# A change to a kernel

A Trainium2 kernel in raw Bass. Each change is traced through the code before it is run; then its result is given, and at the end why.

## The inputs

From the reference program:

~~~python
D_MODEL = 1024
BATCH = 1
SEQ = 512
DEPTH = 2
N_MIXERS = 2
N_RET_LAYERS = (DEPTH + 1) // 2
N_CONV_LAYERS = DEPTH // 2
RET_HEADS = 4
RET_DK = 256
RET_DV = 512
RET_QK = RET_HEADS * RET_DK
RET_V = RET_HEADS * RET_DV
RET_IN = 2 * RET_QK + 2 * RET_V
RET_CHUNK = 128
ROPE_BASE = 10000.0
CONV_WIDTH = 31
MOE_GROUPS = 4
MOE_EXPERTS_PER_GROUP = 8
MOE_EXPERTS = MOE_GROUPS * MOE_EXPERTS_PER_GROUP
MOE_TOPK = 2
MOE_FF = 512
MOE_BLOCK = 128
NORM_EPS = 1e-6
kernel_name = "hybrid_retention_conformer_hmoe"
_drawn_inputs = setup_inputs
def setup_inputs(seed: int = 0) -> dict:
    key = jax.random.key(seed)
    ks = iter(jax.random.split(key, 32))
    D = D_MODEL
    f32 = jnp.float32
    def nrm(shape, scale):
        return jax.random.normal(next(ks), shape, f32) * scale
    x = jax.random.normal(next(ks), (BATCH, SEQ, D), f32)
    offs = jax.random.randint(next(ks), (BATCH, 1), 0, 1024, dtype=jnp.int32)
    positions = (jnp.arange(SEQ, dtype=jnp.int32)[None, :] + offs).astype(jnp.int32)
    return {
        "x": x,
        "positions": positions,
        "norm_mix_g": 1.0 + nrm((DEPTH, D), 0.01),
        "norm_ffn_g": 1.0 + nrm((DEPTH, D), 0.01),
        "ret_w_in": nrm((N_RET_LAYERS, D, RET_IN), D ** -0.5),
        "ret_head_g": 1.0 + nrm((N_RET_LAYERS, RET_V), 0.01),
        "ret_w_out": nrm((N_RET_LAYERS, RET_V, D), RET_V ** -0.5),
        "conv_w_pw1": nrm((N_CONV_LAYERS, D, 2 * D), D ** -0.5),
        "conv_b_pw1": nrm((N_CONV_LAYERS, 2 * D), 0.01),
        "conv_w_dw": nrm((N_CONV_LAYERS, CONV_WIDTH, D), CONV_WIDTH ** -0.5),
        "conv_b_dw": nrm((N_CONV_LAYERS, D), 0.01),
        "conv_ln_g": 1.0 + nrm((N_CONV_LAYERS, D), 0.01),
        "conv_ln_b": nrm((N_CONV_LAYERS, D), 0.01),
        "conv_w_pw2": nrm((N_CONV_LAYERS, D, D), D ** -0.5),
        "conv_b_pw2": nrm((N_CONV_LAYERS, D), 0.01),
        "moe_w_rg": nrm((DEPTH, D, MOE_GROUPS), D ** -0.5),
        "moe_b_rg": nrm((DEPTH, MOE_GROUPS), 0.01),
        "moe_w_re": nrm((DEPTH, D, MOE_EXPERTS), D ** -0.5),
        "moe_b_re": nrm((DEPTH, MOE_EXPERTS), 0.01),
        "moe_w_gate": nrm((DEPTH, MOE_EXPERTS, D, MOE_FF), D ** -0.5),
        "moe_w_up": nrm((DEPTH, MOE_EXPERTS, D, MOE_FF), D ** -0.5),
        "moe_w_down": nrm((DEPTH, MOE_EXPERTS, MOE_FF, D), MOE_FF ** -0.5),
        "final_norm_g": 1.0 + nrm((D,), 0.01),
    }
def setup_inputs(seed=0):
    import zlib
    import numpy as np
    out = dict(_drawn_inputs(seed))
    spreads = {}
    factors = {'ret_head_g': 12.794,
     'conv_b_pw1': 3.908,
     'conv_b_dw': 3.539,
     'conv_ln_g': 33.315,
     'conv_ln_b': 32.31,
     'conv_b_pw2': 21.432,
     'moe_b_rg': 15.118,
     'final_norm_g': 32.057,
     'norm_ffn_g': 5.572,
     'moe_b_re': 4.593}
    for name, (base, spread) in spreads.items():
        noise = np.random.default_rng([zlib.crc32(name.encode()), seed]).standard_normal(out[name].shape)
        drawn = base * np.exp(spread * noise) if base else spread * noise
        out[name] = jnp.asarray(drawn.astype(out[name].dtype))
    for name, factor in factors.items():
        out[name] = (out[name] * factor).astype(out[name].dtype)
    return out
~~~

## The kernel

This version passes the check below. Parts that the changes do not touch are left out, as marked.

~~~python
from contextlib import ExitStack
import numpy as np
import concourse.bass as bass
from concourse import mybir
ALU = mybir.AluOpType
ACT = mybir.ActivationFunctionType
F32 = mybir.dt.float32
F32R = mybir.dt.float32r
I32 = mybir.dt.int32
U32 = mybir.dt.uint32
AX = mybir.AxisListType.X
P = 128
S = 512
D = 1024
NT = S // P
KT = D // P
HEADS, DK, DV = 4, 256, 512
QK, RV = HEADS * DK, HEADS * DV
WIDTH = 31
PAD = WIDTH - 1
NG, NPG = 4, 8
NE = NG * NPG
FF = 512
NL = 2
EPS = 1e-6
BLK = 32
QW = D // 4
GRP = 8
NBLK = 72
BIG = 1.0e6
FAR = 1.0e30
SLOT = 4096
NSLOT = 6
NWT = 4
TILES = 8
C_ID, C_TRI, C_ONE, C_IOTA, C_MOD = 0, 128, 256, 384, 456
C_INV, C_QOFF, C_REV4, C_REV32, C_A = 584, 585, 586, 590, 622
C_EYE, C_HALVES, NCONST = 630, 662, 698
G_MIX, G_FFN, G_HEAD, B_PW1, B_DW, LN_G, LN_B, W_DW = 0, 16, 32, 48, 64, 72, 80, 88
G_ROWS = W_DW + KT * WIDTH
NPAR = G_ROWS + NL * KT
DEPTH = 3
LOOPED = NE // DEPTH * DEPTH
SPARE = 3 * DEPTH
ROUNDS = 2
HELD = (15, 13)
DVE_HOT = 5
DIAGS = 16
TWO_PI = 6.283185307179586
PI = 3.1415925
ROUND = 12582912.0
TURN = (6.28125, 0.0019350051879882812, 3.0199159819567e-07)
class Link:
    def __init__(self, eng, sem):
        self.eng, self.sem, self.n = eng, sem, 0
    def sent(self, ins):
        ins.then_inc(self.sem, 1)
        self.n = self.n + 1
    def wait(self):
        self.eng.wait_ge(self.sem, self.n)
    def done(self, ins):
        self.sent(ins)
        self.wait()
def program(nc, x_in, pos_in, const_in, decay_in, par_in, w_qk, w_v, w_g, w_out, w_pw1, w_pw2, b_pw2,
            w_router, b_router, w_gu0, w_gu1, w_down, g_final, tok_in, out):
    with ExitStack() as ctx:
        def sb(name, shape, dt=F32):
            return ctx.enter_context(nc.sbuf_tensor(name, shape, dt))
        def sem(name):
            return ctx.enter_context(nc.semaphore(name))
        def sems(name, n):
            return [sem(f"{name}{i}") for i in range(n)]
        def next_tensor():
            return -(-nc.sbuf_base // 32) * 32
        ps = ctx.enter_context(nc.psum_tensor("ps", [P, 8, 512], F32))
# ... lines 76 to 88 left out
        trig = sb("trig", [P, 2, S])
# ... lines 90 to 109 left out
        def over(name, shape, under, words):
            return nc.alloc_sbuf_tensor_at(name, shape, F32R, offset=under + 4 * words)
# ... lines 112 to 121 left out
        y_hi = over("y_hi", [P, QW], area_c_at, route_at)
        y_lo = over("y_lo", [P, QW], area_c_at, route_at + QW)
        slot_tok = over("slot_tok", [P, S], area_c_at, route_at + 2 * QW)
        ident = const[:, C_ID:C_ID + P]
        ones = const[:, C_ONE:C_ONE + P]
        eps = small[:, 0:1]
        ss = small[:, 4:8]
        rt = small[:, 8:12]
        rstd = small[:, 12:16]
# ... lines 131 to 134 left out
        xn = area_a[:, :].rearrange("p (i d) -> p i d", i=NT)
# ... lines 136 to 164 left out
        group_hot = room[:, 1768:1784].rearrange("p (i g) -> p i g", i=NT)
        pick, best, second, gate = (room[:, 1784 + 4 * n:1788 + 4 * n] for n in range(4))
        slot_of, first_slot = room[:, 1800:1808], room[:, 1808:1816]
        coef = coef_r[:, :, :].bitcast(F32)
        ranki, blki = room[:, 1816:1824].bitcast(I32), room[:, 1824:1832].bitcast(I32)
        count, blocks, upto = room[:, 1832:1864].bitcast(I32), room[:, 1864:1896], room[:, 1896:1928]
        places = [ring[:, n, :] for n in range(NSLOT)] + \
            [area_c[:, 0:SLOT], area_b[:, 0:SLOT], hT[:, :, :].rearrange("p k s -> p (k s)"), spare[:, :]]
        gfin = bias_2[:, :]
        hot_blocks = bias_2[:, S:S + (8 - DVE_HOT) * NBLK].rearrange("p (j b) -> p j b", b=NBLK)
        tok_number = trig[:, 0, :]
        slot_loaded = sems("slot_loaded", 3 * DEPTH + 1)
        x_loaded = sems("x_loaded", NT)
        const_loaded = sem("const_loaded")
        first_loaded = sem("first_loaded")
        decay_loaded = sem("decay_loaded")
        par_loaded = sem("par_loaded")
        router_loaded = sem("router_loaded")
        pos_loaded = sem("pos_loaded")
        gfin_loaded = sem("gfin_loaded")
        out_stored = sem("out_stored")
        dve_link = sem("dve_link")
        act_link = sem("act_link")
        root_ready = sem("root_ready")
        x_root_ready, x_scale_ready = sem("x_root_ready"), sem("x_scale_ready")
        xn_ready = sem("xn_ready")
        hT_mm = sem("hT_mm")
        hT_even = sem("hT_even")
        hT_odd = sem("hT_odd")
        hi_ready, lo_ready, tile_used = sem("hi_ready"), sem("lo_ready"), sem("tile_used")
        hThi_ready, hTlo_ready, oTlo_ready = sem("hThi_ready"), sem("hTlo_ready"), sem("oTlo_ready")
        combined = sem("combined")
        cum_ready = sem("cum_ready")
        idx_mm = sem("idx_mm")
        rstd_ready = sem("rstd_ready")
        slots_spread = sem("slots_spread")
        slots_hot = sem("slots_hot")
        rank_mm = sem("rank_mm")
        onehot_ready = sem("onehot_ready")
        logit_mm = sem("logit_mm")
        logitT_mm = sem("logitT_mm")
        logitT_ready = sem("logitT_ready")
# ... lines 207 to 209 left out
        rot_ready, sT_ready, on_ready, x_added = (
            sem(n) for n in ("rot_ready", "sT_ready", "on_ready", "x_added"))
# ... lines 212 to 224 left out
        def both(name):
            return sems(name, NL)
# ... lines 227 to 230 left out
        tok_loaded, slot_known, tok_hot, y_split, y_rounded, first_mm, second_mm, added = (
            both(n) for n in ("tok_loaded", "slot_known", "tok_hot", "y_split", "y_rounded", "first_mm", "second_mm", "added"))
# ... lines 233 to 236 left out
        def expert_base(l, s):
            return after_ret[s] + l * (16 * loads_of[s] + in_conv[s])
# ... lines 239 to 243 left out
        def diagonal(c, n):
            return diag[:, c, n, :] if n < DIAGS else diag_more[:, (n - DIAGS) * KT + c, :]
        def tile_column(output, k):
            return (k % 4) * D + (k // 4) * 512 if output else k * 512
        A, B = 0, 4
        block = ctx.enter_context(nc.Block())
        @block.sync
        def _(sp):
            def load_slot(s, w):
                sp.dma_start(places[s], w).then_inc(slot_loaded[s], 16)
# ... lines 254 to 269 left out
            def load_first(s, l):
                w, e = first_in[s]
                load_slot(s, w[l, e])
# ... lines 273 to 282 left out
            def first_experts(l, tiles):
                for s, (w, e) in enumerate(first_in[:6]):
                    if s < 4:
                        sp.wait_ge(lo_ready, tiles[s])
                    elif s == 4:
                        sp.wait_ge(tile_used, NWT + tiles[4])
                    load_slot(s, w[l, e])
# ... lines 290 to 361 left out
            for i in range(NT):
                sp.wait_ge(xn_ready, 4 * 3 + i + 1)
                sp.dma_start(out[i * P:(i + 1) * P, :], xn[:, i, :]).then_inc(out_stored, 16)
            sp.wait_ge(out_stored, 16 * NT)
        @block.gpsimd
        def _(pool):
            def split_lo(n, place, s, at):
                pool.wait_ge(hi_ready, n + 1)
                nc.gpsimd.tensor_tensor(w_lo[:, place, :], ring[:, s, at:at + 512],
                                        w_hi[:, place, :].bitcast(F32), ALU.subtract).then_inc(lo_ready, 1)
            with pool.Fori(0, HEADS) as h:
                for s in range(4):
                    for k in range(TILES):
                        split_lo(4 * TILES * h + (s * TILES + k), k % NWT, s, tile_column(s == 3, k))
            for l in range(NL):
                if l == 1:
                    for n in range(pw1_tiles + 2 * TILES):
                        split_lo(ret_tiles + n, n % NWT, n // TILES % 4, tile_column(False, n % TILES))
                pool.wait_ge(first_known[l], 1)
                for j in range(DVE_HOT, 8):
                    nc.gpsimd.tensor_scalar(hot_blocks[:, j - DVE_HOT, :], const[:, C_IOTA:C_IOTA + NBLK],
                                            first_slot[:, j:j + 1], None, ALU.is_equal).then_inc(pool_hot, 1)
                for j in range(DVE_HOT, 8):
                    pool.wait_ge(pool_hot, l * (8 - DVE_HOT) + (j - DVE_HOT + 1))
                    nc.gpsimd.tensor_tensor(
                        block_hot_r[:, :, j, :],
                        hot_blocks[:, j - DVE_HOT:j - DVE_HOT + 1, :].to_broadcast([P, 3, NBLK]),
                        coef[:, :, j:j + 1].to_broadcast([P, 3, NBLK]), ALU.mult).then_inc(spread_pool[l], 1)
                pool.wait_ge(idx_ready[l], 1)
                pool.wait_ge(tok_loaded[l], 16)
                total = pool.value_load(cum[0:1, NE:NE + 1], min_val=NE, max_val=NBLK - 1)
                with pool.Fori(0, total) as t:
                    pool.wait_ge(tok_hot[l], t + 1)
                    pool.nop(nofuse=True)
                    pool.tensor_copy(slot_now[:, :], slots[:, bass.ds(t, 1)]).then_inc(slot_known[l], 1)
                    pool.wait_ge(slot_known[l], t + 1)
                    pool.wait_ge(second_mm[l], t + 1)
                    pool.nop(nofuse=True)
                    nc.gpsimd.tensor_scalar(slot_tok[:, :], tok_number, slot_now[:, 0:1], None,
                                            ALU.is_equal).then_inc(tok_hot[l], 1)
        @block.scalar
        def _(act):
            link = Link(act, act_link)
            def norm_roots(n, x_ready):
                for i in range(NT):
                    x_ready(i)
                    link.done(nc.scalar.activation(xn[:, i, :], x[:, i, :], ACT.Square, accum_out=ss[:, i:i + 1]))
                    nc.scalar.activation(rt[:, i:i + 1], ss[:, i:i + 1], ACT.Sqrt, bias=eps,
                                         scale=1.0 / D).then_inc(root_ready, 1)
            def split_hi(n, place, s, at):
                act.wait_ge(tile_used, n + 1)
                nc.scalar.copy(w_hi[:, place, :], ring[:, s, at:at + 512]).then_inc(hi_ready, 1)
            def norm_hi(n, m, gain, tiles=range(KT)):
                for k in tiles:
                    act.wait_ge(hT_mm, KT * n + k + 1)
                    nc.scalar.activation(hT_hi[:, k, :], ps[:, k, :], ACT.Copy,
                                         scale=par[:, gain + k:gain + k + 1]).then_inc(hThi_ready, 1)
            def first_half(added, count):
                for i in range(NT):
                    act.wait_ge(added, count + i + 1)
                    link.sent(nc.scalar.activation(area_a[:, i * 512:(i + 1) * 512], x[:, i, 0:512], ACT.Square,
                                                   accum_out=ss_first[:, i:i + 1]))
                link.wait()
                link.done(nc.scalar.activation(ss_bias, ss_first, ACT.Identity, bias=eps, scale=1.0 / D))
            def turned_x(n, added, count):
                def turned(k):
                    act.wait_ge(hT_mm, KT * n + k + 1)
                    nc.scalar.copy(hT[:, k, :], ps[:, k, :]).then_inc(hT_even, 1)
                def second_half(i):
                    act.wait_ge(added, count + i + 1)
                    link.sent(nc.scalar.activation(area_a[:, 2048 + i * 512:2048 + (i + 1) * 512], x[:, i, 512:D],
                                                   ACT.Square, accum_out=ss[:, i:i + 1]))
                def root(i):
                    nc.scalar.activation(rt[:, i:i + 1], ss[:, i:i + 1], ACT.Sqrt, bias=ss_bias[:, i:i + 1],
                                         scale=1.0 / D).then_inc(root_ready, 1)
# ... lines 437 to 449 left out
            def expert_norm(l):
                nc.scalar.activation(small[:, 40:41], small[:, 0:1], ACT.Exp)
                act.wait_ge(rstd_ready, l + 1)
                for i in range(NT):
                    nc.scalar.activation(xn[:, i, :], x[:, i, :], ACT.Copy, scale=rstd[:, i:i + 1]) \
                        .then_inc(xn_ready, 1)
            def expert_blocks(l):
                act.wait_ge(exp_arg[l], 1)
                nc.scalar.activation(group_exp, group_exp, ACT.Exp).then_inc(exp_ready[l], 1)
                act.wait_ge(exp_arg[l], 2)
                nc.scalar.activation(expert_exp, expert_exp, ACT.Exp).then_inc(exp_ready[l], 1)
                act.wait_ge(slots_hot, l + 1)
                nc.scalar.copy(slot_hot_r[:, :, :].rearrange("p j (g s) -> p j g s", g=4),
                               hgT[:, :, :].unsqueeze(2).to_broadcast([P, 8, 4, BLK])).then_inc(slots_spread, 1)
                act.wait_ge(cum_ready, l + 1)
                total = act.value_load(cum[0:1, NE:NE + 1], min_val=NE, max_val=NBLK - 1)
                act.wait_ge(idx_ready[l], 1)
                with act.Fori(0, total) as t:
                    act.wait_ge(gu_mm[l], t + 1)
                    nc.scalar.activation(sg_e[:, :], ps[:, 2, 0:P], ACT.Silu).then_inc(silu_ready[l], 1)
                    act.wait_ge(y_mm[l], t + 1)
                    act.wait_ge(second_mm[l], t + 1)
                    nc.scalar.activation(y_hi[:, :], ps[:, 3, P:P + QW], ACT.Copy,
                                         scale=slots[:, bass.ds(t + NBLK, 1)]).then_inc(y_rounded[l], 1)
# ... lines 474 to 479 left out
                def split(s, first, last):
                    for k in range(first, last):
                        split_hi(4 * TILES * h + (s * TILES + k), k % NWT, s, tile_column(s == 3, k))
# ... lines 483 to 537 left out
            def split_conv(first, last):
                for n in range(first, last):
                    if n % TILES == 0:
                        s = n // TILES % 4
                        act.wait_ge(slot_loaded[s], expert_base(1, s) - in_conv[s] + (16 if n < pw1_tiles else 32))
                    split_hi(ret_tiles + n, n % NWT, n // TILES % 4, tile_column(False, n % TILES))
            split_conv(0, 2)
            nc.scalar.activation(small[:, 40:41], small[:, 0:1], ACT.Sqrt)
            norm_roots(1, lambda i: act.wait_ge(combined, i + 1))
            norm_hi(2, 1, G_MIX + KT, range(0, KT // 2))
            split_conv(2, NWT)
# ... lines 549 to 568 left out
            for c in range(4):
                act.wait_ge(shifted, c + 1)
                nc.scalar.activation(z_squares[:, c, :], z[:, c, :], ACT.Square).then_inc(squared, 1)
            act.wait_ge(conv_mm, 2)
            for c in (4, 5):
                nc.scalar.activation(z[:, c, :], ps[:, c, :], ACT.Identity,
                                     bias=par[:, B_DW + c:B_DW + c + 1]).then_inc(z_ready, 1)
            for c in (4, 5):
                act.wait_ge(z_ready, c + 1)
                nc.scalar.activation(z_squares[:, c, :], z[:, c, :], ACT.Square).then_inc(squared, 1)
            nc.scalar.activation(small[:, 40:41], small[:, 0:1], ACT.Sqrt)
            act.wait_ge(var_ready, 1)
# ... lines 581 to 588 left out
                act.wait_ge(zh_ready, k + 1)
                nc.scalar.copy(hT_hi[:, k, :], z[:, k, :]).then_inc(hThi_ready, 1)
            split_conv(pw1_tiles + NWT, pw1_tiles + 2 * TILES)
            nc.scalar.activation(small[:, 40:41], small[:, 0:1], ACT.Sqrt)
            first_half(x2_added, 0)
            turned_x(3, x2_added, NT)
            expert_norm(1)
            expert_blocks(1)
            nc.scalar.activation(small[:, 40:41], small[:, 0:1], ACT.Sqrt)
            norm_roots(3, lambda i: act.wait_ge(combined, NT + i + 1))
        @block.tensor
        def _(pe):
            def turn_norm(n):
                for i in range(NT):
                    pe.wait_ge(xn_ready, 4 * (n - 1) + i + 1)
                    for k in range(KT):
                        last = nc.tensor.transpose(ps[:, k, i * P:(i + 1) * P], xn[:, i, k * P:(k + 1) * P], ident)
                        if i == NT - 1:
                            last.then_inc(hT_mm, 1)
            def turn_x(added, count):
                for k in range(KT):
                    for i in range(NT):
                        if k == 0:
                            pe.wait_ge(added, count - NT)
                        elif k == KT // 2:
                            pe.wait_ge(added, count - NT + i + 1)
                        last = nc.tensor.transpose(ps[:, k, i * P:(i + 1) * P], x[:, i, k * P:(k + 1) * P], ident)
                    last.then_inc(hT_mm, 1)
            def stay_awake(bank, times):
                for _ in range(times):
                    nc.tensor.matmul(ps[:, bank, :], ident, const[:, 0:512], start=True, stop=True)
            def three(at, lhs, rhs, start, stop):
                nc.tensor.matmul(at, lhs[0], rhs[0], start=start, stop=False)
                nc.tensor.matmul(at, lhs[0], rhs[1], start=False, stop=False)
                return nc.tensor.matmul(at, lhs[1], rhs[0], start=False, stop=stop)
            def product(number, bank, weights_stand, operand=None, begin=True, last=True, tiles=range(TILES),
                        split=None, turned=None, done=None):
                tokens = operand or (hT_hi, hT_lo)
                for k in tiles:
                    w = (w_hi[:, k % NWT, :], w_lo[:, k % NWT, :])
                    pe.wait_ge(lo_ready, number(k) + 1)
                    if split is not None:
                        pe.wait_ge(hThi_ready, split[0] + k + 1)
                        pe.wait_ge(hTlo_ready, split[0] + k + 1)
                    if turned is not None:
                        pe.wait_ge(oT_ready, turned + (k + 1))
                        pe.wait_ge(oTlo_ready, turned + (k + 1))
                    row = k % 4 if operand else k
                    for m in range(4):
                        if split is not None and k == tiles[0] and 0 < m < split[1]:
                            pe.wait_ge(hTlo_ready, split[0] + m + 1)
                        cols = slice(m * P, (m + 1) * P)
                        start, stop = begin and k == tiles[0], last and k == tiles[-1]
                        if weights_stand:
                            ins = three(ps[:, bank + m, :], [t[:, cols] for t in w], [t[:, row, :] for t in tokens],
                                        start, stop)
                        else:
                            ins = three(ps[:, bank + m, :], [t[:, row, cols] for t in tokens], w, start, stop)
                        if done is not None and k == tiles[-1] and m < 3:
                            ins.then_inc(done, 1)
                    ins.then_inc(tile_used, 1)
            def pick_rows(l, t):
                pe.wait_ge(rows_known[l], t + 1)
                if not (isinstance(t, int) and t == 0):
                    pe.wait_ge(staged[l], t)
                for i in range(NT):
                    for g in range(4):
                        last = nc.tensor.matmul(ps[32 * g:32 * g + 32, 0, 0:QW], block_rows[:, i, :],
                                                xn[:, i, g * QW:(g + 1) * QW],
                                                start=(i == 0), stop=(i == NT - 1), tile_position=(0, 32 * g))
                last.then_inc(pick_mm[l], 1)
            def route(l):
                for k in range(KT):
                    pe.wait_ge(hT_odd if k % 2 else hT_even, 4 * l + k // 2 + 1)
                    at = 64 * (k % 2)
                    last = nc.tensor.matmul(ps[at:at + NG + NE, 0, :], wr[:, l, k, :], hT[:, k, :],
                                            start=(k < 2), stop=(k >= KT - 2), tile_position=(0, at))
                last.then_inc(logitT_mm, 1)
                pe.wait_ge(logitT_ready, l + 1)
                for i in range(NT):
                    last = nc.tensor.matmul(ps[:, 1, i * 64:i * 64 + NG + NE], logitsT[:, i * P:(i + 1) * P],
                                            const[0:64 + NG + NE, C_HALVES:C_HALVES + NG + NE], start=True, stop=True)
                last.then_inc(logit_mm, 1)
                stay_awake(4, 6)
                pe.wait_ge(onehot_ready, l + 1)
                nc.tensor.matmul(ps[:, 5, 0:9 * NE], counting[:, 0, :], onehot_r[:, :], start=True, stop=False)
                for j in range(8):
                    last = nc.tensor.matmul(
                        ps[:, 5, (j + 1) * NE:9 * NE].rearrange("p (r e) -> p r e", e=NE), counting[:, 1, :],
                        onehot_r[:, j * NE:(j + 1) * NE].unsqueeze(1).to_broadcast([P, 8 - j, NE]),
                        start=False, stop=(j == 7))
                last.then_inc(rank_mm, 1)
                stay_awake(4, 4)
                for i in range(NT):
                    pe.wait_ge(xn_ready, 4 * (2 * l) + i + 1)
                pick_rows(l, 0)
                pe.wait_ge(cum_ready, l + 1)
                after_first = pe.value_load(cum[0:1, 1:2], min_val=1, max_val=NBLK - 1)
                pe.wait_ge(slots_spread, l + 1)
                for j in range(8):
                    if j < DVE_HOT:
                        pe.wait_ge(spread_ready[l], j + 1)
                    else:
                        pe.wait_ge(spread_pool[l], j + 1 - DVE_HOT)
                    last = nc.tensor.matmul(ps[:, 1, 0:3 * NBLK].rearrange("p (q b) -> p q b", q=3), slot_hot_r[:, j, :],
                                            block_hot_r[:, :, j, :], start=(j == 0), stop=(j == 7))
                last.then_inc(idx_mm, 1)
                return after_first
            def put_rows(half, bank, done):
                for i in range(2):
                    cols = slice((2 * half + i) * P, (2 * half + i + 1) * P)
                    for n, part in enumerate((y_hi, y_lo)):
                        for g in range(4):
                            rows = slice(32 * g, 32 * g + 32)
                            last = nc.tensor.matmul(ps[:, bank + g, i * QW:(i + 1) * QW], slot_tok[rows, cols],
                                                    part[rows, :], start=(i == 0 and n == 0), stop=(i == 1 and n == 1),
                                                    tile_position=(32 * g, 0))
                last.then_inc(done, 1)
            def one_block(l, t, turns, s_gu0, s_gu1, s_down):
                gate_up = [places[s].rearrange("p (k w f) -> p k w f", k=KT // 2, w=2) for s in (s_gu0, s_gu1)]
                down = places[s_down].rearrange("p (k d) -> p k d", k=4)
                pe.wait_ge(hgT_ready[l], t + 1)
                for n, (s, done) in enumerate(((s_gu0, gu_half), (s_gu1, gu_mm))):
                    pe.wait_ge(slot_loaded[s], 16 * turns[n] + (expert_base(l, s) + 16))
                    for k in range(KT // 2):
                        for g in range(4):
                            last = nc.tensor.matmul(ps[32 * g:32 * g + 32, 2, 0:256], hgT[:, n * (KT // 2) + k, :],
                                                    gate_up[n][:, k, :, g * P:(g + 1) * P],
                                                    start=(n == 0 and k == 0), stop=(n == 1 and k == KT // 2 - 1),
                                                    tile_position=(0, 32 * g))
                    last.then_inc(done[l], 1)
                    if n == 0:
                        pe.wait_ge(y_split[l], t + 1)
                        pe.wait_ge(tok_hot[l], t + 1)
                        pe.wait_ge(added[l], 4 * t + 4)
                        put_rows(0, 4, first_mm[l])
                pick_rows(l, t + 1)
                pe.wait_ge(added[l], 4 * t + 6)
                put_rows(1, 4, second_mm[l])
                pe.wait_ge(aT_ready[l], t + 1)
                if s_down == SPARE:
                    pe.wait_ge(slot_loaded[SPARE], 16 * l + 16)
                else:
                    pe.wait_ge(slot_loaded[s_down], 16 * turns[1] + (expert_base(l, s_down) + 16))
                for k in range(4):
                    for g in range(4):
                        last = nc.tensor.matmul(ps[32 * g:32 * g + 32, 3, P:P + QW], aT_e[:, k * BLK:(k + 1) * BLK],
                                                down[:, k, g * 256:(g + 1) * 256],
                                                start=(k == 0), stop=(k == 3), tile_position=(0, 32 * g))
                last.then_inc(y_mm[l], 1)
            def experts(l, after_first):
                with pe.Fori(0, after_first) as t:
                    one_block(l, t, (0, 0), 0, 1, SPARE)
                with pe.Fori(0, LOOPED // DEPTH) as turn:
                    for n in range(1, DEPTH + 1):
                        if n == 1:
                            first = pe.value_load(cum[0:1, bass.ds(DEPTH * turn + 1, 1)], min_val=1, max_val=NBLK - 2)
                        else:
                            first = after
                        after = pe.value_load(cum[0:1, bass.ds(DEPTH * turn + (n + 1), 1)], min_val=1, max_val=NBLK - 1)
                        with pe.Fori(first, after) as t:
                            one_block(l, t, (turn, turn + n // DEPTH), *slots_of[n % DEPTH])
                e = NE - 1
                first = pe.value_load(cum[0:1, e:e + 1], min_val=1, max_val=NBLK - 2)
                after = pe.value_load(cum[0:1, e + 1:e + 2], min_val=1, max_val=NBLK - 1)
                with pe.Fori(first, after) as t:
                    one_block(l, t, (e // DEPTH, e // DEPTH), *slots_of[e % DEPTH])
                total = pe.value_load(cum[0:1, NE:NE + 1], min_val=NE, max_val=NBLK - 1)
                pe.wait_ge(y_split[l], total + 1)
                pe.wait_ge(tok_hot[l], total + 1)
                pe.wait_ge(added[l], 4 * total + 4)
                put_rows(0, 0, first_mm[l])
                stay_awake(4, 2)
                put_rows(1, 4, second_mm[l])
            pe.sem_inc(tile_used, NWT)
            pe.wait_ge(const_loaded, 16)
            for i in range(NT):
                pe.wait_ge(x_loaded[i], 16)
                for k in range(KT):
                    last = nc.tensor.transpose(ps[:, k, i * P:(i + 1) * P], x[:, i, k * P:(k + 1) * P], ident)
                    if i == NT - 1:
                        last.then_inc(hT_mm, 1)
            pe.wait_ge(hTlo_ready, 1)
            stay_awake(0, 3)
            for h in range(HEADS):
                def tile(s):
                    return lambda k: 4 * TILES * h + (s * TILES + k)
                pe.wait_ge(x_added, 8 * h + 4)
                if h == 0:
                    product(tile(0), A, True, split=(0, 4), last=False, tiles=range(TILES - 1))
                    pe.wait_ge(x_added, 8)
                    pe.wait_ge(rstd_spread, NT)
                    nc.tensor.matmul(ps[:, B + 3, :], ones, sg[:, 0, :], start=True, stop=True).then_inc(rows_mm, 1)
                    product(tile(0), A, True, split=(0, 0), begin=False, tiles=range(TILES - 1, TILES))
                    pe.wait_ge(rows_copied, 1)
                else:
                    product(tile(0), A, True)
                pe.wait_ge(x_added, 8 * h + 8)
                product(tile(1), B, False)
                pe.wait_ge(rot_ready, 4 * h + 4)
# ... lines 789 to 817 left out
                last.then_inc(sums_turned, 1)
                product(tile(3), A, False, operand=gated, tiles=range(3, 4), turned=4 * h, begin=False)
                pe.wait_ge(on_ready, 4 * h + 4)
                pe.wait_ge(o_var, h + 1)
                product(tile(3), B, False, operand=gated, tiles=range(4, 8))
            turn_x(x_added, 8 * HEADS + 8)
            experts(0, route(0))
            pe.wait_ge(combined, 2)
            stay_awake(0, 1)
            pe.wait_ge(combined, NT)
            turn_norm(2)
            for j in range(4):
                if j >= 2:
                    pe.wait_ge(u_ready, 2 * j - 2)
                product(lambda k: ret_tiles + j * TILES + k, 4 * (j % 2), True, split=(KT, 4))
            def sum_channels(bank, tiles, first, begin, end):
                for g in range(4):
                    last = nc.tensor.matmul(ps[32 * g:32 * g + 32, bank, :], ones[:, 0:BLK], tiles[:, first + g, :],
                                            start=begin, stop=end, tile_position=(0, 32 * g))
                return last
            def sum_quarters(bank, tiles, channels, begin, end):
                for c in channels:
                    for g in range(4):
                        last = nc.tensor.matmul(ps[32 * g:32 * g + 32, bank, 0:P], ones[:, 0:BLK],
                                                tiles[:, c, g * P:(g + 1) * P], start=begin and c == channels[0],
                                                stop=end and c == channels[-1], tile_position=(0, 32 * g))
                return last
            def spread_quarters(at, part):
                for g in range(4):
                    rows = slice(32 * g, 32 * g + 32)
                    last = nc.tensor.matmul(ps[:, 4 + g, at:at + P], ones[rows, :], part[rows, :], start=True,
                                            stop=True, tile_position=(32 * g, 0))
                return last
            def square(r, c):
                return slice(32 * r, 32 * r + 32), slice(32 * c, 32 * c + 32)
            for m in range(ROUNDS):
                pe.wait_ge(u_ready, (6, 8)[m])
                for n in range(WIDTH - HELD[m]):
                    if m == 1 and n == 5:
                        pe.wait_ge(z_ready, 4)
                        sum_channels(0, z, 0, True, True).then_inc(half_mm, 1)
                    if m == 1 and n == 8:
                        pe.wait_ge(half_ready, 1)
                        nc.tensor.matmul(ps[:, 1, :], ones, sums, start=True, stop=True).then_inc(shift_mm, 1)
                    if n == 0 or n == DIAGS:
                        pe.wait_ge(diag_ready, KT if n == 0 else KT + 4)
                    for c in range(4):
                        for r in range(4):
# ... lines 866 to 888 left out
            pe.wait_ge(zv_ready, 2)
            sum_quarters(0, z, range(4, KT), False, True).then_inc(sums_mm, 1)
            pe.wait_ge(squared, 6)
            pe.wait_ge(squared_v, 2)
            sum_quarters(2, z_squares, range(4, KT), False, True).then_inc(sums_mm, 1)
            pe.wait_ge(mean_known, 1)
            spread_quarters(0, ln_mean).then_inc(mean_mm, 1)
# ... lines 896 to 907 left out
        def _(dve):
            link = Link(dve, dve_link)
            V = nc.vector
            def scale_norm(n, tiles=range(NT)):
                for i in tiles:
                    dve.wait_ge(root_ready, 4 * (n - 1) + i + 1)
                    link.done(V.reciprocal(rstd[:, i:i + 1], rt[:, i:i + 1]))
                    if n < 4:
                        V.tensor_scalar(xn[:, i, :], x[:, i, :], rstd[:, i:i + 1], None, ALU.mult) \
                            .then_inc(xn_ready, 1)
                    else:
                        V.scalar_tensor_tensor(out=xn[:, i, :], in0=x[:, i, :], scalar=rstd[:, i:i + 1],
                                               in1=gfin[:, :], op0=ALU.mult, op1=ALU.mult).then_inc(xn_ready, 1)
            def turned_x(n):
                for k in range(1, KT, 2):
                    dve.wait_ge(hT_mm, KT * n + k + 1)
                    V.tensor_copy(hT[:, k, :], ps[:, k, :]).then_inc(hT_odd, 1)
            def expert_norm(l, n):
                dve.wait_ge(root_ready, 4 * (n - 1) + NT)
                V.reciprocal(rstd[:, :], rt[:, :]).then_inc(rstd_ready, 1)
            def norm_lo(n, m, gain, tiles=range(KT)):
                for k in tiles:
                    dve.wait_ge(hThi_ready, KT * m + k + 1)
                    V.scalar_tensor_tensor(out=hT_lo[:, k, :], in0=ps[:, k, :], scalar=par[:, gain + k:gain + k + 1],
                                           in1=hT_hi[:, k, :].bitcast(F32), op0=ALU.mult, op1=ALU.subtract) \
                        .then_inc(hTlo_ready, 1)
            def first_max(l, scores, best, rev, n, oh, ready=None):
                shape = [P, NT, n]
                link.done(V.tensor_tensor(eq[:, :, 0:n], scores, best.unsqueeze(2).to_broadcast(shape), ALU.is_equal))
                link.done(V.tensor_tensor(eq[:, :, 0:n], eq[:, :, 0:n], rev.unsqueeze(1).to_broadcast(shape), ALU.mult))
                link.done(V.tensor_reduce(pick[:, :], eq[:, :, 0:n], AX, ALU.max))
                ins = V.tensor_tensor(oh, eq[:, :, 0:n], pick[:, :].unsqueeze(2).to_broadcast(shape), ALU.is_equal)
                if ready is None:
                    link.done(ins)
                else:
                    ins.then_inc(ready, 1)
            def know_rows(l, t):
# ... lines 945 to 953 left out
                V.tensor_tensor(block_rows[:, :, :], both_hot[:, 0:NT, :], both_hot[:, NT:2 * NT, :], ALU.add) \
                    .then_inc(rows_known[l], 1)
                V.tensor_scalar(pos[:, :], pos[:, :], -float(BLK), None, ALU.add).then_inc(hot_step[l], 1)
            def stage(l, t):
                if not (isinstance(t, int) and t == 0):
                    dve.wait_ge(hgT_ready[l], t)
                dve.wait_ge(pick_mm[l], t + 1)
                V.transpose(hg[:, :, :].rearrange("p k s -> p (k s)"), ps[:, 0, 0:QW]).then_inc(staged[l], 1)
            def turned_block(l, t):
                dve.wait_ge(staged[l], t + 1)
                V.tensor_tensor(hgT[:, :, :], hg[:, :, :],
                                par[:, G_ROWS + KT * l:G_ROWS + KT * (l + 1)].unsqueeze(2).to_broadcast([P, KT, BLK]),
                                ALU.mult).then_inc(hgT_ready[l], 1)
            def route(l):
# ... lines 968 to 1032 left out
                link.sent(V.tensor_tensor(slot_of, pos[:, :], first_slot, ALU.subtract))
                V.tensor_scalar(pos[:, :], pos[:, :], -float(BLK), None, ALU.add).then_inc(hot_step[l], 1)
                link.wait()
                V.sem_inc(first_known[l], 1)
# ... lines 1037 to 1058 left out
                V.sem_inc(idx_ready[l], 1)
            def add_tile(i, bank):
                return V.tensor_tensor(x[:, i, :].rearrange("p (g c) -> p g c", g=4),
                                       x[:, i, :].rearrange("p (g c) -> p g c", g=4),
                                       ps[:, bank:bank + 4, i % 2 * QW:(i % 2 + 1) * QW], ALU.add)
            def expert_blocks(l, n):
                total = dve.value_load(cum[0:1, NE:NE + 1], min_val=NE, max_val=NBLK - 1)
                with dve.Fori(0, total) as t:
                    know_rows(l, t + 1)
                    dve.wait_ge(first_mm[l], t + 1)
                    add_tile(0, 4).then_inc(added[l], 1)
                    add_tile(1, 4).then_inc(added[l], 1)
                    dve.wait_ge(silu_ready[l], t + 1)
                    V.tensor_tensor(a_e[:, :], sg_e[:, :], ps[:, 2, P:2 * P], ALU.mult).then_inc(act_ready[l], 1)
                    dve.wait_ge(act_ready[l], t + 1)
                    V.transpose(aT_e[:, :], a_e[:, :]).then_inc(aT_ready[l], 1)
                    stage(l, t + 1)
                    turned_block(l, t + 1)
                    dve.wait_ge(second_mm[l], t + 1)
                    add_tile(2, 4).then_inc(added[l], 1)
                    add_tile(3, 4).then_inc(added[l], 1)
                    dve.wait_ge(y_rounded[l], t + 1)
                    V.scalar_tensor_tensor(out=y_lo[:, :], in0=ps[:, 3, P:P + QW],
                                           scalar=slots[:, bass.ds(t + NBLK, 1)], in1=y_hi[:, :].bitcast(F32),
                                           op0=ALU.mult, op1=ALU.subtract).then_inc(y_split[l], 1)
                if l == 1:
                    dve.wait_ge(gfin_loaded, 32)
                for i in range(NT):
                    if i % 2 == 0:
                        dve.wait_ge(second_mm[l] if i else first_mm[l], total + 1)
                    dve.wait_ge(added[l], 4 * total + (i + 1))
                    add_tile(i, 4 if i > 1 else 0).then_inc(combined, 1)
                    if i > 1:
                        scale_norm(n, [i - 2])
                scale_norm(n, [NT - 2, NT - 1])
            V.memset(small[:, 0:4], EPS).then_inc(pad_zero, 1)
            link.done(V.memset(cum[:, 0:1], 0))
            dve.wait_ge(par_loaded, 16)
            norm_lo(0, 0, G_MIX, range(0, KT // 2))
            V.sem_inc(x_added, 4)
            norm_lo(0, 0, G_MIX, range(KT // 2, KT))
            V.sem_inc(x_added, 4)
            dve.wait_ge(const_loaded, 16)
            dve.wait_ge(pos_loaded, 16)
            link.done(V.tensor_copy(ang, area_b[:, 0:S].bitcast(I32)))
            link.done(V.tensor_scalar(ang, ang, const[:, C_INV:C_INV + 1], None, ALU.mult))
# ... lines 1105 to 1132 left out
            with dve.Fori(0, HEADS) as h:
                for n, dst in enumerate((qT, kT)):
# ... lines 1135 to 1144 left out
                    V.tensor_tensor(dst[:, 0, :], tmp[:, 0, :], tmp[:, 1, :], ALU.subtract).then_inc(rot_ready, 1)
                    V.tensor_tensor(dst[:, 1, :], tmp[:, 2, :], tmp[:, 3, :], ALU.add).then_inc(rot_ready, 1)
                for j in range(NT):
                    dve.wait_ge(sc_mm, 4 * h + (j + 1))
# ... lines 1149 to 1154 left out
                def gate_head(f):
                    dve.wait_ge(o_squared, 4 * h + (f + 1))
                    dve.wait_ge(sg_ready, 4 * h + (f + 1))
                    V.scalar_tensor_tensor(out=sg[:, f, :], in0=ps[:, B + f, :],
                                           scalar=par[:, bass.ds(4 * h + (G_HEAD + f), 1)], in1=sg[:, f, :],
                                           op0=ALU.mult, op1=ALU.mult).then_inc(on_ready, 1)
                def gated_lo(f):
                    dve.wait_ge(oT_ready, 4 * h + (f + 1))
                    V.tensor_tensor(oT_lo[:, f, :], sg[:, f, :], oT_hi[:, f, :].bitcast(F32), ALU.subtract) \
                        .then_inc(oTlo_ready, 1)
# ... lines 1165 to 1200 left out
            def glu(j):
                for c in (2 * j, 2 * j + 1):
                    dve.wait_ge(sig_ready, c + 1)
                    V.scalar_tensor_tensor(out=uT[:, c, PAD:PAD + S], in0=ps[:, 4 * (j % 2) + c % 2, :],
                                           scalar=par[:, B_PW1 + c:B_PW1 + c + 1], in1=sig[:, c % 2, :],
                                           op0=ALU.add, op1=ALU.mult).then_inc(u_ready, 1)
# ... lines 1207 to 1255 left out
            def centre(c):
                V.tensor_tensor(z[:, c, :], z[:, c, :], mean, ALU.subtract).then_inc(centred, 1)
            def scale_z(c):
                dve.wait_ge(centred, c + 1)
                V.scalar_tensor_tensor(out=z[:, c, :].rearrange("p (g s) -> p g s", g=4), in0=ps[:, 4:8, P:2 * P],
                                       scalar=1.0 / BLK, in1=z[:, c, :].rearrange("p (g s) -> p g s", g=4),
                                       op0=ALU.mult, op1=ALU.mult).then_inc(zn_ready, 1)
# ... lines 1263 to 1290 left out
_NAMES = ("x_in", "pos_in", "const_in", "decay_in", "par_in", "w_qk", "w_v", "w_g", "w_out", "w_pw1", "w_pw2", "b_pw2",
# ... lines 1292 to 1314 left out
def kernel(**inputs):
# ... lines 1316 to 1319 left out
    def strips(w):
        return w.reshape(NL, 4, KT, BLK).transpose(1, 3, 0, 2).reshape(P, NL * KT)
    def columns(w):
        return w.reshape(-1, P).T
    def crossed(w):
        return w.reshape(2, 4, 4, BLK, -1).transpose(0, 2, 1, 3, 4).reshape(D, -1)
# ... lines 1326 to 1331 left out
    def slots(w):
        n = w.shape[1]
        return w.reshape(KT, P, n, 512).transpose(2, 1, 0, 3).reshape(n, P, SLOT)
    def tiled(w):
        rows, cols = w.shape[2:]
        return w.reshape(NL, NG, NPG, 4, rows // P, BLK, cols).transpose(0, 2, 1, 3, 5, 4, 6).reshape(NL, NE, P, SLOT)
# ... lines 1338 to 1354 left out
    aps = [nc.dram_tensor(n, arrays[n].shape, mybir.dt.from_np(arrays[n].dtype), kind="ExternalInput").ap()
           for n in _NAMES]
    out = nc.dram_tensor("out", (S, D), F32, kind="ExternalOutput").ap()
# ... lines 1358 to 1361 left out
~~~

## The check

Each version is built for the chip and then run in the instruction-level simulator with its race detector on. The run must end, and the outputs must be finite and agree with the reference within bounds. A version can fail by a data race, a semaphore race, a deadlock, NaN or inf, wrong values, a read of memory that it has not written, or a refusal by the build. The simulator fills memory that was never written with NaN and refuses most reads of bytes that still belong to an earlier tile.

## Change 1, to the kernel above

~~~diff
--- before.py
+++ after.py
@@ -46,6 +46,7 @@
 HELD = (15, 13)
 DVE_HOT = 5
 DIAGS = 16
+WARM = 3
 TWO_PI = 6.283185307179586
 PI = 3.1415925
 ROUND = 12582912.0
@@ -171,6 +172,8 @@
         places = [ring[:, n, :] for n in range(NSLOT)] + \
             [area_c[:, 0:SLOT], area_b[:, 0:SLOT], hT[:, :, :].rearrange("p k s -> p (k s)"), spare[:, :]]
         gfin = bias_2[:, :]
+        def last_sums(i):
+            return ps[:, 4:8, i % 2 * QW:(i % 2 + 1) * QW]
         hot_blocks = bias_2[:, S:S + (8 - DVE_HOT) * NBLK].rearrange("p (j b) -> p j b", b=NBLK)
         tok_number = trig[:, 0, :]
         slot_loaded = sems("slot_loaded", 3 * DEPTH + 1)
@@ -194,6 +197,7 @@
         hi_ready, lo_ready, tile_used = sem("hi_ready"), sem("lo_ready"), sem("tile_used")
         hThi_ready, hTlo_ready, oTlo_ready = sem("hThi_ready"), sem("hTlo_ready"), sem("oTlo_ready")
         combined = sem("combined")
+        last_mm = sem("last_mm")
         cum_ready = sem("cum_ready")
         idx_mm = sem("idx_mm")
         rstd_ready = sem("rstd_ready")
@@ -405,7 +409,11 @@
             def norm_roots(n, x_ready):
                 for i in range(NT):
                     x_ready(i)
-                    link.done(nc.scalar.activation(xn[:, i, :], x[:, i, :], ACT.Square, accum_out=ss[:, i:i + 1]))
+                    if n == 3 and i > 1:
+                        link.done(nc.scalar.activation(xn[:, i, :].rearrange("p (g c) -> p g c", g=4), last_sums(i),
+                                                       ACT.Square, accum_out=ss[:, i:i + 1]))
+                    else:
+                        link.done(nc.scalar.activation(xn[:, i, :], x[:, i, :], ACT.Square, accum_out=ss[:, i:i + 1]))
                     nc.scalar.activation(rt[:, i:i + 1], ss[:, i:i + 1], ACT.Sqrt, bias=eps,
                                          scale=1.0 / D).then_inc(root_ready, 1)
             def split_hi(n, place, s, at):
@@ -595,13 +603,15 @@
             expert_norm(1)
             expert_blocks(1)
             nc.scalar.activation(small[:, 40:41], small[:, 0:1], ACT.Sqrt)
-            norm_roots(3, lambda i: act.wait_ge(combined, NT + i + 1))
+            norm_roots(3, lambda i: act.wait_ge(combined, NT + i + 1) if i < 2 else act.wait_ge(last_mm, 1))
         @block.tensor
         def _(pe):
             def turn_norm(n):
                 for i in range(NT):
                     pe.wait_ge(xn_ready, 4 * (n - 1) + i + 1)
                     for k in range(KT):
+                        if i == 0 and k == KT // 2:
+                            pe.wait_ge(combined, NT)
                         last = nc.tensor.transpose(ps[:, k, i * P:(i + 1) * P], xn[:, i, k * P:(k + 1) * P], ident)
                         if i == NT - 1:
                             last.then_inc(hT_mm, 1)
@@ -694,14 +704,19 @@
                                             block_hot_r[:, :, j, :], start=(j == 0), stop=(j == 7))
                 last.then_inc(idx_mm, 1)
                 return after_first
-            def put_rows(half, bank, done):
+            def put_x(i, groups):
+                for g in groups:
+                    nc.tensor.matmul(ps[:, 4 + g, i % 2 * QW:(i % 2 + 1) * QW], ident, x[:, i, g * QW:(g + 1) * QW],
+                                     start=(i == 2), stop=False)
+            def put_rows(half, bank, done, fresh=True):
                 for i in range(2):
                     cols = slice((2 * half + i) * P, (2 * half + i + 1) * P)
                     for n, part in enumerate((y_hi, y_lo)):
                         for g in range(4):
                             rows = slice(32 * g, 32 * g + 32)
                             last = nc.tensor.matmul(ps[:, bank + g, i * QW:(i + 1) * QW], slot_tok[rows, cols],
-                                                    part[rows, :], start=(i == 0 and n == 0), stop=(i == 1 and n == 1),
+                                                    part[rows, :], start=(fresh and i == 0 and n == 0),
+                                                    stop=(i == 1 and n == 1),
                                                     tile_position=(32 * g, 0))
                 last.then_inc(done, 1)
             def one_block(l, t, turns, s_gu0, s_gu1, s_down):
@@ -754,13 +769,23 @@
                 with pe.Fori(first, after) as t:
                     one_block(l, t, (e // DEPTH, e // DEPTH), *slots_of[e % DEPTH])
                 total = pe.value_load(cum[0:1, NE:NE + 1], min_val=NE, max_val=NBLK - 1)
+                pe.wait_ge(added[l], 4 * total + 4)
+                if l == 1:
+                    put_x(2, range(3))
                 pe.wait_ge(y_split[l], total + 1)
                 pe.wait_ge(tok_hot[l], total + 1)
-                pe.wait_ge(added[l], 4 * total + 4)
                 put_rows(0, 0, first_mm[l])
-                stay_awake(4, 2)
-                put_rows(1, 4, second_mm[l])
+                if l == 1:
+                    put_x(2, range(3, 4))
+                    put_x(3, range(4))
+                    put_rows(1, 4, last_mm, fresh=False)
+                else:
+                    stay_awake(4, 2)
+                    put_rows(1, 4, second_mm[l])
             pe.sem_inc(tile_used, NWT)
+            pe.wait_ge(pad_zero, 2)
+            for _ in range(WARM):
+                nc.tensor.matmul(ps[:, 0, :], trig[:, 0, 0:P], trig[:, 0, :], start=True, stop=True)
             pe.wait_ge(const_loaded, 16)
             for i in range(NT):
                 pe.wait_ge(x_loaded[i], 16)
@@ -773,7 +798,8 @@
             for h in range(HEADS):
                 def tile(s):
                     return lambda k: 4 * TILES * h + (s * TILES + k)
-                pe.wait_ge(x_added, 8 * h + 4)
+                if h > 0:
+                    pe.wait_ge(x_added, 8 * h + 4)
                 if h == 0:
                     product(tile(0), A, True, split=(0, 4), last=False, tiles=range(TILES - 1))
                     pe.wait_ge(x_added, 8)
@@ -824,7 +850,6 @@
             experts(0, route(0))
             pe.wait_ge(combined, 2)
             stay_awake(0, 1)
-            pe.wait_ge(combined, NT)
             turn_norm(2)
             for j in range(4):
                 if j >= 2:
@@ -915,6 +940,11 @@
                     if n < 4:
                         V.tensor_scalar(xn[:, i, :], x[:, i, :], rstd[:, i:i + 1], None, ALU.mult) \
                             .then_inc(xn_ready, 1)
+                    elif i > 1:
+                        V.scalar_tensor_tensor(out=xn[:, i, :].rearrange("p (g c) -> p g c", g=4), in0=last_sums(i),
+                                               scalar=rstd[:, i:i + 1],
+                                               in1=gfin[:, :].rearrange("p (g c) -> p g c", g=4),
+                                               op0=ALU.mult, op1=ALU.mult).then_inc(xn_ready, 1)
                     else:
                         V.scalar_tensor_tensor(out=xn[:, i, :], in0=x[:, i, :], scalar=rstd[:, i:i + 1],
                                                in1=gfin[:, :], op0=ALU.mult, op1=ALU.mult).then_inc(xn_ready, 1)
@@ -1083,15 +1113,16 @@
                                            op0=ALU.mult, op1=ALU.subtract).then_inc(y_split[l], 1)
                 if l == 1:
                     dve.wait_ge(gfin_loaded, 32)
-                for i in range(NT):
+                for i in range(2 if l == 1 else NT):
                     if i % 2 == 0:
                         dve.wait_ge(second_mm[l] if i else first_mm[l], total + 1)
                     dve.wait_ge(added[l], 4 * total + (i + 1))
                     add_tile(i, 4 if i > 1 else 0).then_inc(combined, 1)
                     if i > 1:
                         scale_norm(n, [i - 2])
-                scale_norm(n, [NT - 2, NT - 1])
+                scale_norm(n, range(NT) if l == 1 else [NT - 2, NT - 1])
             V.memset(small[:, 0:4], EPS).then_inc(pad_zero, 1)
+            V.memset(trig[:, 0, :], 0.0).then_inc(pad_zero, 1)
             link.done(V.memset(cum[:, 0:1], 0))
             dve.wait_ge(par_loaded, 16)
             norm_lo(0, 0, G_MIX, range(0, KT // 2))
~~~

### Trace

1. Hunks in order.
 - `WARM = 3`: a constant.
 - `last_sums(i)`: a view of banks 4 to 7, columns `i % 2 * 256` onward, shape [128, 4, 256].
 - `last_mm`: one new semaphore.
 - `norm_roots`: for n == 3 and i > 1, the Square reads `last_sums(i)`; the final call waits `last_mm >= 1` for i = 2, 3.
 - `turn_norm`: waits `combined >= NT` at i == 0, k == 4; the wait in front of the call goes.
 - `put_x`, and `put_rows(..., fresh)`: x enters PSUM banks 4 to 7 through an identity matmul.
 - `experts` tail: the `added` wait moves up; l == 1 uses `put_x` and `last_mm`.
 - PE start: waits `pad_zero >= 2`, then three matmuls of `trig[:, 0, :]` into bank 0.
 - Head loop: the `x_added` wait is skipped at h == 0.
 - `scale_norm`: for n == 4 and i > 1, reads `last_sums(i)`.
 - DVE tail: two adds instead of four at l == 1; a new memset of `trig[:, 0, :]`.

2. Warm matmuls. `V.memset(small[:, 0:4], EPS)` and `V.memset(trig[:, 0, :], 0.0)` each add 1 to `pad_zero`, so PE at 2 reads written bytes: lhsT [128,128], rhs [128,512], both F32 as `sb` defaults. Output is 512 words, one bank. Bank 0 is written again by the transposes on the same engine; the Trainium skill's TensorE page says matmuls complete in program order.

3. Can the later rotary writes to `trig` overtake those PE reads? DVE first runs `norm_lo(0, 0, G_MIX, ...)`, which waits `hThi_ready >= 1`. ACT gives that after `hT_mm >= 1`, and PE gives `hT_mm` on a transpose behind the warm matmuls. The write-after-read is ordered. The token numbers reach `trig` much later still.

4. `pad_zero` had one printed increment and now has two, both on DVE in queue order. A waiter for 1 still gets the eps memset. A waiter or increment in the left-out part of `kernel` cannot be judged; the printed lines show none that conflicts.

5. Skipped `x_added >= 4` at h == 0. It held PE until DVE had issued `norm_lo`'s reads of banks 0 to 3. `product(..., split=(0, 4))` at k = 0 waits `hTlo_ready >= 1` before bank 0, then `hTlo_ready >= m + 1` for m = 1, 2, 3 before bank m. ACT read each bank before DVE did, through `hThi_ready`. Later k write the same four banks. The wait for 8 before the bank 7 matmul stays. Closed.

6. `turn_norm(2)`. Before it PE has `combined >= 2`, so the adds of tiles 0 and 1 from banks 0 to 3 are done. With i = 0, `xn_ready >= 5` follows `scale_norm(n, [0])`, and k = 0..3 writes banks 0 to 3. DVE may be in `add_tile(3, 4)`, which reads banks 4 to 7. At k = 4 PE waits `combined >= 4`, given by that last add. For `combined` to reach 4 DVE needs `second_mm`, already issued, and `root_ready >= 5` from ACT, which needs `combined >= 1`. No cycle.

7. What does `added` count at the tail? In block t PE waits `added[l] >= 4 * t + 4`, and each DVE trip adds four. At t = 0 that means 4 from the left-out prologue; t = 0 ends at 8; a middle t = 20 ends at 88; after the last trip t = total - 1 the value is 4 * total + 4. So the moved wait means every add into x is finished and DVE no longer reads banks 4 to 7. `put_x(2, range(3))` then reads a finished `x[:, 2, :]` and may write banks 4, 5, 6. The wait rests on completed trips only, so placing it before `y_split` makes no cycle.

8. Accumulation. For bank 4 + g: `put_x(2)` has start=True and writes columns 0:256, clearing the bank's bits. `put_x(3)` has start=False and writes columns 256:512, whose bits are clear, so it overwrites. `put_rows(1, 4, last_mm, fresh=False)` adds i = 0 (tile 2) to 0:256 and i = 1 (tile 3) to 256:512, hi and lo parts. The sum is x plus the last block, what `add_tile` made before. For bank 7, `put_x(2, range(3, 4))` precedes `put_x(3, range(4))`, so its start clears nothing needed. `put_rows(0, 0)` between the two `put_x(2, ...)` calls uses banks 0 to 3. The bank's quadrant bits match because both matmul forms write 128 partitions.

9. Row tiles: group g goes only to bank 4 + g, so two different 32-row tiles never share a bank. The full-array matmul before it is on the same PE queue. Operands of `put_x` are `ident` and x, the pair that the transposes already take as one dtype; N is 256. Legal.

10. Who still expects `second_mm[1]` at total + 1? Pool and ACT wait t + 1 for t < total, at most total. DVE's `range(2 if l == 1 else NT)` takes only `first_mm` at i == 0. `combined` at l == 1 ends at NT + 2 = 6; ACT's waits are 5 and 6. The output DMAs wait on `xn_ready` 13 to 16, which `scale_norm(n, range(NT))` still supplies.

11. Final norm. ACT for i = 2 waits `last_mm >= 1`, given by the last `put_rows` matmul, and by PE order all earlier ones are complete. Square reads [128, 4, 256] and writes xn as [128, 4, 256]. DVE waits `root_ready >= 15`, so its PSUM read follows `last_mm` through ACT, and its write of `xn[:, 2, :]` follows the Square's scratch write. `gfin` was taken as 1024 wide and splits into 4 by 256; only one input is in PSUM. The DVE reads of x tiles 0 and 1 are its own finished adds, guarded by `combined` and `root_ready`.

12. Do ACT and DVE meet in banks 4 to 7? After `root_ready` 15, ACT starts the Square of `last_sums(3)`, columns 256:512 of banks 4 to 7, while DVE after a reciprocal reads `last_sums(2)`, columns 0:256 of the same banks. No semaphore separates them. The Trainium skill's PSUM page says that two reading engines in one bank and quadrant also raise a collision on the chip. Both accesses are reads, so there is no memory-order hazard in them; the check runs in the simulator, and whether its conflict test includes two reads is not settled by the printed lines. This stays an open danger.

13. Other bank pairs at the tail: DVE's `add_tile(0, 0)` and `add_tile(1, 0)` read banks 0 to 3 while PE writes 4 to 7. `put_rows(0, 0)` waits `y_split >= total + 1`, behind the last reads of bank 3 by ACT and DVE and of bank 0 by `stage`. Disjoint or ordered.

14. Weighing. Counts, start flags and values agree, and no wait is left without its increment. The riskiest new access is the DVE read of `last_sums(2)` beside the ACT Square of `last_sums(3)`; its data order is closed by `root_ready` after `act.wait_ge(last_mm, 1)`, and only a read-against-read bank rule could reject it. The smaller risk is an unseen use of `pad_zero`. The forecast is a pass, with B as the alternative.

Verdict before the run: it passes the check (chance of passing: 72 in 100).

### Result

The version failed with a data race.

~~~text
PsumBankConflict: PSUM bank conflict (core 0): DVE READ(ps) and the earlier Activation READ(ps) both use PSUM bank 4, partitions 0-31, and nothing orders them: the earlier instruction is Activation instruction #569 and engine DVE is only synchronized with Activation instructions through #568.
Prior Instruction I-1572 : ACT Activation wait:S[last_mm]>=1 out=[dt.float32@area_a_set+3072:[[4096, 128], [1, 1024]], dt.float32@small_set+7:[[64, 128], [1, 1]]] in=[dt.float32@ps_set+2304:[[4096, 128], [512, 4], [1, 256]], 0, 1, 0] func=ActivationFunctionType.Square  update:S[act_link]++1
Current Instruction I-7807 : DVE TensorScalarPtr wait:S[dve_link]>=130 out=[dt.float32@area_a_set+2048:[[4096, 128], [1, 1024]]] in=[dt.float32@ps_set+2048:[[4096, 128], [512, 4], [1, 256]], dt.float32@small_set+14:[[64, 128], [1, 1]], dt.float32@bias_2_set:[[1024, 128], [1, 1024]]] op0=AluOpType.mult reverse0=False op1=AluOpType.mult reverse1=False apply_transpose=False is_tensor_scalar_addr=False is_scalar_tensor_tensor=True is_tensor_tensor_scan=False negate_second_output=False  update:S[xn_ready]++1
~~~

## Trying a fix

Step 12 found it. I-1572 is the ACT Square of `last_sums(3)` (`ps_set+2304`), #569; I-7807 is the DVE read of `last_sums(2)` (`ps_set+2048`), ordered only through #568. Both need bank 4; DVE must wait for `root_ready` 16 instead of 15.

~~~diff
--- before.py
+++ after.py
@@ -936,5 +936,5 @@
             def scale_norm(n, tiles=range(NT)):
                 for i in tiles:
-                    dve.wait_ge(root_ready, 4 * (n - 1) + i + 1)
+                    dve.wait_ge(root_ready, 4 * (n - 1) + (NT if n == 4 and i > 1 else i + 1))
                     link.done(V.reciprocal(rstd[:, i:i + 1], rt[:, i:i + 1]))
                     if n < 4:
~~~

`root_ready` reaches 16 with the Sqrt of tile 3, which ACT issues after `link.done` on the Square of `last_sums(3)`. Both DVE reads of banks 4 to 7 then follow both ACT reads. ACT needs only `last_mm` and its own link there, so no cycle arises, and earlier norms keep their counts. The remaining risk is a wrong value or a later fault that the stop hid; little code runs after it, so a pass is likely. Chance of passing: 92 in 100.

The patched version passed the check.

The run confirms that the later wait clears the reported bank conflict and that the values agree; the patched version was not run on a chip. It cures the fault. It gives up the overlap of tile 2's final scaling, its reciprocal included, with ACT's Square and Sqrt of tile 3. "DVE must wait" is too strong: giving tiles 2 and 3 different banks, ordered against the adds there, would also separate the reads.

## Why change 1 failed

The Trainium skill's PSUM page decides it: ScalarE and VectorE may not access one bank and quadrant at once, two reads and disjoint columns included, and colliding reads there mostly returned wrong data. On a chip the failing version could meet this when the reads overlap. Before the change ACT squared `x[:, i, :]` in SBUF, so DVE alone read the last sums in PSUM.

The trace in hindsight. Step 12 found the exact pair but misjudged it. It says "there is no memory-order hazard in them" and that the simulator's test for two reads "is not settled by the printed lines". The check counts a data race as a failure, the result line classes this bank conflict as one, and the page cited in the same step counts reads against reads. A missing order plus a shared bank was enough to forecast a data race.

Step 14 says that the data order of the new access is closed by `root_ready`. That is true against PE's writes, but it does not bear on ACT's next read, and the forecast of a pass gave that too little weight. The printed loop in `norm_roots` goes straight on to the Square of tile 3 with nothing that waits for DVE. The patched version leaves that loop alone and makes DVE wait for its end.

Steps 7 and 8, on the `added` count and the start flags, hold.

To carry over. When a change makes ACT and DVE read PSUM directly in a tile-by-tile pipeline, check whether ACT's read of tile i+1 shares a bank and quadrant with DVE's read of tile i. Treat any unordered pair of accesses by two different engines to one bank and quadrant as a conflict, even when both only read and their columns are disjoint.
